# A change to a kernel

A Trainium2 kernel in raw Bass. Each change is traced through the code before it is run; then its result is given, and at the end why.

## The inputs

From the reference program:

~~~python
D_MODEL = 1024
BATCH = 1
SEQ = 256
DEPTH = 2
ATTN_WIDTH = D_MODEL // 2
HEAD_DIM = 64
N_ATTN_HEADS = ATTN_WIDTH // HEAD_DIM
DILATED_PATTERNS = ((128, 1), (512, 4), (2048, 16))
REL_BUCKETS = 32
REL_MAX_DISTANCE = 1024
SSM_WIDTH = D_MODEL - ATTN_WIDTH
SSM_GROUP = 16
SSM_GROUPS = SSM_WIDTH // SSM_GROUP
SSM_STATE = 64
STEP_MIN = 1e-3
STEP_MAX = 1e-1
PEER_HEADS = 8
PEER_KEYS = 128
PEER_EXPERTS = PEER_KEYS * PEER_KEYS
PEER_QUERY_DIM = 128
PEER_TOPK = 16
PEER_CHUNK = 128
EPS = 1e-6
NEG_INF = -1e30
kernel_name = "hybrid_dilated_attn_s5_peer_encoder"
_drawn_inputs = setup_inputs
def setup_inputs(seed: int = 0) -> dict:
    key = jax.random.key(seed)
    ks = jax.random.split(key, 24)
    f32 = jnp.float32
    def nrm(k, shape, scale):
        return jax.random.normal(k, shape, f32) * scale
    mix_in = 3 * ATTN_WIDTH + SSM_WIDTH
    ssm_shape = (DEPTH, 2, SSM_GROUPS, SSM_STATE)
    return {
        "x": nrm(ks[0], (BATCH, SEQ, D_MODEL), 1.0),
        "w_in": nrm(ks[1], (DEPTH, D_MODEL, mix_in), D_MODEL ** -0.5),
        "w_out": nrm(ks[2], (DEPTH, D_MODEL, D_MODEL), D_MODEL ** -0.5),
        "rel_bias": nrm(ks[3], (REL_BUCKETS, N_ATTN_HEADS), 0.5),
        "g_attn": 1.0 + nrm(ks[4], (DEPTH, ATTN_WIDTH), 0.05),
        "g_ssm": 1.0 + nrm(ks[5], (DEPTH, SSM_WIDTH), 0.05),
        "norm_mix": 1.0 + nrm(ks[6], (DEPTH, D_MODEL), 0.05),
        "norm_ffn": 1.0 + nrm(ks[7], (DEPTH, D_MODEL), 0.05),
        "lam_re": -0.5 + nrm(ks[8], ssm_shape, 0.01),
        "lam_im": math.pi * jnp.arange(SSM_STATE, dtype=f32) + nrm(ks[9], ssm_shape, 0.01),
        "log_step": jax.random.uniform(ks[10], (DEPTH, 2, SSM_GROUPS), f32,
                                       minval=math.log(STEP_MIN), maxval=math.log(STEP_MAX)),
        "b_re": nrm(ks[11], (DEPTH, 2, SSM_GROUPS, SSM_STATE, SSM_GROUP), (2 * SSM_GROUP) ** -0.5),
        "b_im": nrm(ks[12], (DEPTH, 2, SSM_GROUPS, SSM_STATE, SSM_GROUP), (2 * SSM_GROUP) ** -0.5),
        "c_re": nrm(ks[13], (DEPTH, 2, SSM_GROUPS, SSM_GROUP, SSM_STATE), (2 * SSM_STATE) ** -0.5),
        "c_im": nrm(ks[14], (DEPTH, 2, SSM_GROUPS, SSM_GROUP, SSM_STATE), (2 * SSM_STATE) ** -0.5),
        "d_skip": nrm(ks[15], (DEPTH, SSM_WIDTH), 1.0),
        "w_glu": nrm(ks[16], (DEPTH, SSM_WIDTH, 2 * SSM_WIDTH), SSM_WIDTH ** -0.5),
        "w_query": nrm(ks[17], (DEPTH, D_MODEL, PEER_HEADS * PEER_QUERY_DIM), D_MODEL ** -0.5),
        "sub_keys": nrm(ks[18], (DEPTH, 2, PEER_HEADS, PEER_KEYS, PEER_QUERY_DIM // 2),
                         (PEER_QUERY_DIM // 2) ** -0.5),
        "expert_u": nrm(ks[19], (DEPTH, PEER_EXPERTS, D_MODEL), D_MODEL ** -0.5),
        "expert_v": nrm(ks[20], (DEPTH, PEER_EXPERTS, D_MODEL), PEER_HEADS ** -0.5),
        "norm_final": 1.0 + nrm(ks[21], (D_MODEL,), 0.05),
    }
def setup_inputs(seed=0):
    import zlib
    import numpy as np
    out = dict(_drawn_inputs(seed))
    spreads = {}
    factors = {}
    for name, (base, spread) in spreads.items():
        noise = np.random.default_rng([zlib.crc32(name.encode()), seed]).standard_normal(out[name].shape)
        drawn = base * np.exp(spread * noise) if base else spread * noise
        out[name] = __import__('jax').numpy.asarray(drawn.astype(out[name].dtype))
    for name, factor in factors.items():
        out[name] = (out[name] * factor).astype(out[name].dtype)
    return out
~~~

## The kernel

This version passes the check below. Parts that the changes do not touch are left out, as marked.

~~~python
import concourse.bass as bass
from concourse import mybir
from contextlib import ExitStack
F32 = mybir.dt.float32
F32R = mybir.dt.float32r
U32 = mybir.dt.uint32
ALU = mybir.AluOpType
ACT = mybir.ActivationFunctionType
AX = mybir.AxisListType
P = 128
D = 1024
S = 256
DEPTH = 2
AW = 512
HD = 64
NH = 8
NQ = 4
DC = D // P
TT = S // P
NT = 8
PAIRS = NT // 2
PH = 8
PK = 128
# ... lines 24 to 33 left out
NCONST = 3 * P + 32
TOEP = 2 * S
HEAD_UPS = 6
EARLY = HEAD_UPS * PH
AHEAD = 8
HOT = 4
SLOTS = 6
BATCHES = 4
N_BATCH = S // HOT
EARLY_LD = EARLY // 4
U_LD = EARLY // 4 + (PK - EARLY) // 2
GATE_BANKS = 3
FREE_AHEAD = 3
RAW = AHEAD - FREE_AHEAD
SPLIT = PK - RAW
V_LD = EARLY_LD + (PK - EARLY) // 2
# ... lines 50 to 55 stand in the diff
            norm_final, ssm_par, ssm_b, ssm_c, consts, bucket_rows, out):
    ctx = ExitStack()
    with ctx:
        def sb(name, shape, dt=F32):
            return ctx.enter_context(nc.sbuf_tensor(name, shape, dt))
        def sem(name):
            return ctx.enter_context(nc.semaphore(name))
        cst = sb("cst", [P, NCONST])
        ident, antiident, iota = cst[:, 0:P], cst[:, P:2 * P], cst[:, 2 * P:3 * P]
        steps_ab = cst[:, 3 * P:3 * P + 32]
        iota16 = cst[:, 2 * P:2 * P + TOPK]
        gain = sb("gain", [P, 28])
        g_mix, g_ffn, g_cat, d_skip = gain[:, 0:8], gain[:, 8:16], gain[:, 16:24], gain[:, 24:28]
        tiny = sb("tiny", [P, 4])
        eps_c, half_pi_c, one_c = tiny[:, 0:1], tiny[:, 1:2], tiny[:, 2:3]
        apart = sb("apart", [P, HOT, PK])
# ... lines 72 to 76 left out
        v_hl = [sb(f"v_hl{i}", [P, 2, D], F32R) for i in range(2)]
        w_hl = [sb(f"w_hl{i}", [P, 2, S], F32R) for i in range(2)]
        u_raw = [sb(f"u_raw{i}", [P, DC, P]) for i in range(2)]
        v_raw_all = sb("v_raw", [P, 2 * D])
        v_raw = [v_raw_all[:, i * D:(i + 1) * D] for i in range(2)]
# ... lines 82 to 89 left out
        early_hl = [u_hl[0][:, :, :, :], u_hl[1][:, :, :, :]] + [
            v_hl[i][:, :, :].rearrange("p r (k n) -> p r k n", k=DC) for i in range(2)]
        iota_ps_cols = slice(S, S + PK)
        h_raw = v_hl[1][:, :, :].rearrange("p r n -> p (r n)").bitcast(F32).rearrange("p (k t) -> p k t", k=DC)
        early_raw = [u_raw[i][:, :, :].rearrange("p k n -> p (k n)") for i in range(2)] + v_raw
# ... lines 95 to 101 left out
        xs_f = take(TT * D)
        xs = xs_f.rearrange("p (a n) -> p a n", a=TT)
# ... lines 104 to 112 left out
        bias = bias_f.rearrange("p (h n) -> p h n", h=NH)
# ... lines 114 to 139 left out
        w_out_sb = arena[:, big:big + DC * D].rearrange("p (k n) -> p k n", k=DC)
        xn = arena[:, big + DC * D:big + DC * D + TT * D].rearrange("p (a n) -> p a n", a=TT)
# ... lines 142 to 150 left out
        stat = take(32)
# ... lines 152 to 158 left out
        assert big + DC * D + TT * D >= EARLY * S
# ... lines 160 to 180 left out
        xb = xs
        gfin = arena[:, TT * D:TT * D + D]
# ... lines 183 to 196 left out
        ps = ctx.enter_context(nc.psum_tensor("ps", [P, 8, 512], F32))
        toep_d = nc.dram_tensor("toep_scratch", [NH, TOEP], F32, kind="Internal")
        x_d = nc.dram_tensor("x_scratch", [P, TT * D], F32, kind="Internal")
# ... lines 200 to 210 left out
        s_layer = sem("s_layer")
        s_xsum = sem("s_xsum")
        s_rms = sem("s_rms")
# ... lines 214 to 220 left out
        s_coef = sem("s_coef")
# ... lines 222 to 272 left out
        s_hhi = sem("s_hhi")
        s_hlo = sem("s_hlo")
        s_hot1 = sem("s_hot1")
        s_hot2 = [sem(f"s_hot2_{i}") for i in range(2)]
        s_gated = sem("s_gated")
        s_hot_free = sem("s_hot_free")
        s_gmul = sem("s_gmul")
        s_gates = sem("s_gates")
        s_u_ld = [sem(f"s_u_ld{i}") for i in range(2)]
        s_v_ld = [sem(f"s_v_ld{i}") for i in range(2)]
        s_vu_ld = [sem(f"s_vu_ld{i}") for i in range(2)]
        s_uv_ld = [sem(f"s_uv_ld{i}") for i in range(2)]
        s_u_hi = sem("s_u_hi")
        s_v_hi = sem("s_v_hi")
        s_u_lo = sem("s_u_lo")
        s_v_lo = sem("s_v_lo")
# ... lines 289 to 294 stand in the diff
        s_xback = sem("s_xback")
        s_gfin = sem("s_gfin")
        s_fin = sem("s_fin")
        s_out = sem("s_out")
        block = ctx.enter_context(nc.Block())
        def col(ap, i, n=1):
            return ap[:, bass.ds(i, n)]
        def over(ap, n):
            return ap.unsqueeze(1).broadcast_to([ap.shape[0], n, ap.shape[1]])
        @block.sync
        def _(sp):
            sp.dma_start(par, ssm_par[0:1, :, :, :].rearrange("o p k n -> (o p) k n")).then_inc(s_par, 16)
            sp.dma_start(cst[:, :], consts).then_inc(s_const, 16)
            for a in range(TT):
                sp.dma_start(xs[:, a, :], x[a * P:(a + 1) * P, :]).then_inc(s_xin, 16)
            sp.wait_ge(s_relones, 1)
# ... lines 311 to 319 left out
            def load_w(it, kind, n, signal):
                sp.dma_start(w_slot[:, kind:kind + n, :, :],
                             w_in[bass.ds(it, 1), :, kind * D:(kind + n) * D].rearrange("o p n -> (o p) n")
# ... lines 323 to 332 left out
            def first_load(l, part):
# ... lines 334 to 339 left out
                else:
# ... lines 341 to 343 left out
                    sp.dma_start(bias, overlap).then_inc(s_bias, 16)
# ... lines 345 to 347 left out
            def layer(l, more):
                sp.wait_ge(s_layer, 1 + l)
                with sp.Fori(0, NQ - 1) as q:
# ... lines 351 to 367 left out
                for j in range(2):
                    sp.dma_start(w_out_sb[:, 4 * j:4 * j + 4, :],
                                 w_out[bass.ds(l, 1), :, 4 * j * D:(4 * j + 4) * D].rearrange("o p n -> (o p) n")
                                 .rearrange("p (k n) -> p k n", k=4)).then_inc(s_wout[j], 16)
                def first_u(k):
                    sp.dma_start(early_raw[k], expert_u[bass.ds(l * PK + k, 1), :, :]
# ... lines 374 to 392 left out
                def next_v(c, s):
                    sp.wait_ge(s_v_lo, l * PK + c - 1)
                    load_v(l, c, v_raw[s], s_v_ld[s])
                def early_v(c, k):
                    load_v(l, c, early_raw[k], s_vu_ld[k] if k < 2 else s_v_ld[k - 2])
                def early_u(c, k):
                    sp.dma_start(early_raw[k], expert_u[bass.ds(l * PK + c, 1), :, :]
# ... lines 400 to 408 left out
                with sp.Fori(0, PH // 2 - 1) as hp:
# ... lines 410 to 413 left out
                for c in range(EARLY, EARLY + FREE_AHEAD + 2):
                    sp.wait_ge(s_u_lo, l * SPLIT + c - (3 if c < EARLY + 2 else 1))
                    load_u(l, c, c % 2)
                    if c == EARLY + 1:
                        sp.wait_ge(s_u_mm, 2 + l * PK + EARLY)
                        sp.dma_start(h_raw, hT).then_inc(s_hraw, 16)
                for c in range(EARLY + FREE_AHEAD + 2, EARLY + AHEAD):
                    sp.wait_ge(s_u_mm, 2 + l * PK + c - 1)
                    load_u(l, c, c % 2)
                for s in range(2):
                    sp.wait_ge(s_u_mm, 2 + l * PK + EARLY + AHEAD - 1 + s)
                    early_v(s, s)
                sp.wait_ge(s_hot_free, 4 + (l + 1) * N_BATCH)
                early_v(2, 2)
                early_v(3, 3)
                with sp.Fori(0, EARLY // 4 - 1) as i:
                    for k in range(4):
                        sp.wait_ge(s_v_lo, l * PK + i * 4 + k + 1)
                        early_v(i * 4 + k + 4, k)
                for s in range(2):
                    sp.wait_ge(s_v_lo, l * PK + EARLY - 3 + s)
                    load_u(l, EARLY + AHEAD + s, s)
                for s in range(2):
                    next_v(EARLY + s, s)
                sp.wait_ge(s_wt, l * PK + PAR_READ)
                load_par(l + 1 if more else l)
                for j in range(8):
                    next_v(EARLY + j + 2, j % 2)
                    if j % 2:
                        next_u(WIDE_AT + 2 + j // 2, j // 2 % 2)
                    if j == 0:
                        sp.wait_ge(s_wt, l * PK + EARLY)
                        sp.dma_start(xs_f, x_d.ap()).then_inc(s_xback, 16)
                    elif more and j < 5:
                        if j == 1:
                            sp.wait_ge(s_wt, l * PK + W_READ)
                        first_load(l + 1, j - 1)
                def late_loads(i):
                    for s in range(2):
                        next_v(i * 2 + s + WIDE_AT + 2, s)
                        next_u(i * 2 + s + WIDE_AT + WIDE_AHEAD + 2, s)
                late_loads(0)
                sp.wait_ge(s_wt, l * PK + RAW_READ)
                load_c(l + 1 if more else l, raw_at)
                with sp.Fori(0, (WIDE - WIDE_AHEAD - 2) // 2 - 1) as i:
# ... lines 459 to 464 stand in the diff
                first_load(0, part)
# ... lines 466 to 476 stand in the diff
            pe.wait_ge(s_rel, 32)
            pe.matmul(ps[0:NH, 0, :], rel_sb, rows_sb, start=True, stop=True).then_inc(s_toep_mm, 1)
            AHEAD_BANK = (6, 6, 7, 7, 4, 4, 5, 5)
            AHEAD_HALF = (0, 1, 0, 1, 0, 1, 0, 1)
            def transposes(src, a, sem_done):
                for c in range(DC):
                    m = pe.transpose(ps[:, 2 * a + c // 4, (c % 4) * P:(c % 4 + 1) * P],
                                     src[:, a, c * P:(c + 1) * P], ident)
                    if c % 4 == 3:
                        m.then_inc(sem_done, 1)
            def keep_busy(n, bank):
                for _ in range(n):
                    pe.matmul(ps[:, bank, 0:S], ident, cst[:, 0:S], start=True, stop=True)
            with pe.Fori(0, DEPTH) as l:
                pe.wait_ge(s_toep_sb, 1)
                keep_busy(10, 7)
                for a in range(TT):
                    pe.wait_ge(s_xn, 4 * l + a + 1)
                    transposes(xn, a, s_tr)
# ... lines 496 to 610 left out
                def glu(a, ks, last=False):
# ... lines 612 to 616 left out
                    if last:
# ... lines 618 to 676 left out
                transposes(xn, 0, s_tr)
# ... lines 678 to 689 left out
                transposes(xn, 1, s_tr)
                def up(c, hl, bank, o):
# ... lines 692 to 697 left out
                    m.then_inc(s_u_mm, 1)
                def up_wide(c, hl, bank):
# ... lines 700 to 709 left out
                    high(DC - 1).then_inc(s_u_mm, 1)
# ... lines 711 to 713 left out
                def raw_chunk(n):
                    j, k = divmod(n, DC)
                    j += FREE_AHEAD
                    if k == 0:
                        pe.wait_ge(s_u_ld[j % 2], 16 * (l * U_LD + EARLY_LD + j // 2 + 1))
                        if j == FREE_AHEAD:
                            pe.wait_ge(s_hraw, 16 * (l + 1))
                        if j == 4:
                            pe.wait_ge(s_gelu, 2 + l * PK + EARLY)
                    o = AHEAD_HALF[j] * S
                    m = pe.matmul(ps[:, AHEAD_BANK[j], o:o + S], u_raw[j % 2][:, k, :], h_raw[:, k, :],
                                  start=(k == 0), stop=(k == DC - 1))
                    if k == DC - 1:
                        m.then_inc(s_u_mm, 1)
                def up_ahead(c, j, hl):
                    up(c, hl, AHEAD_BANK[j], AHEAD_HALF[j] * S)
                def down(c, s, first=False, last=False):
                    n = l * PK + c
                    pe.wait_ge(s_v_lo, n + 1)
                    pe.wait_ge(s_wt, n + 1)
                    terms = ((0, 0), (0, 1), (1, 0))
                    for a in range(TT):
                        for j, (wp, vp) in enumerate(terms):
                            for half in range(2):
# ... lines 738 to 743 stand in the diff
                    for k in range(DC):
                        m = pe.matmul(ps[:, 6, 0:S], wq_slot[s][:, k, :], hT[:, k, :],
                                      start=(k == 0), stop=(k == DC - 1))
                    m.then_inc(s_q, 1)
                def head_scores(h, s):
                    ih = l * PH + h
                    pe.wait_ge(s_qh, ih + 1)
                    pe.wait_ge(s_sc_sb, 1 + ih)
                    for half in range(2):
                        for a in range(TT):
                            m = pe.matmul(ps[:, half, a * PK:(a + 1) * PK],
                                          qh[half * 64:half * 64 + 64, a * P:(a + 1) * P],
                                          key_slot[half * 64:half * 64 + 64, s, :], start=True, stop=True)
                    m.then_inc(s_sc, 1)
                def head(h, s, following, nth):
                    for j in range(HEAD_UPS):
                        up_early(h * HEAD_UPS + j, (s * HEAD_UPS + j) % 4)
                        if following and j == 2:
                            query(h + 1, 1 - s, nth)
# ... lines 763 to 767 left out
                with pe.Fori(0, PH // 2 - 1) as hp:
# ... lines 769 to 772 left out
                up_ahead(EARLY, 0, early_hl[0])
                up_ahead(EARLY + 1, 1, early_hl[1])
# ... lines 775 to 777 left out
                        m = pe.transpose(ps[:, 2 + k // 2, (k % 2) * S + a * P:(k % 2) * S + (a + 1) * P],
                                         sel[:, k, a, :, :].rearrange("p h j -> p (h j)"), ident)
                m.then_inc(s_seltr, 1)
                up_ahead(EARLY + 2, 2, early_hl[2])
                pe.wait_ge(s_selT, l + 1)
                chunk = 0
                for t in range(N_BATCH):
                    b, batch = t % BATCHES, l * N_BATCH + t
                    pe.wait_ge(s_gates, batch + 2)
                    pe.wait_ge(s_gated, batch + 1)
                    pe.wait_ge(s_hot2[t % 2], l * (N_BATCH // 2) + t // 2 + 1)
                    for j in range(HOT):
                        m = pe.matmul(ps[:, t % GATE_BANKS, j * P:(j + 1) * P], hot2[t % BATCHES][:, j, :].bitcast(F32),
                                      hot1[b][:, j, :], start=True, stop=True)
                    m.then_inc(s_hot_free, 1)
                    if t % 5 < 4 and chunk < RAW * DC:
                        raw_chunk(chunk)
                        chunk += 1
                assert chunk == RAW * DC
                down(0, 0, first=True)
                down(1, 1)
                with pe.Fori(0, EARLY // 2 - 1) as i:
                    for s in range(2):
                        down(i * 2 + s + 2, s)
                for j in range(AHEAD):
                    c = EARLY + j
                    down(c, j % 2)
                    if j % 2:
                        pe.wait_ge(s_gelu, 2 + l * PK + c + 1)
                        up_wide(WIDE_AT + j // 2, early_hl[j // 2 % 2], AHEAD_BANK[j])
                with pe.Fori(0, (WIDE - WIDE_AHEAD) // 4) as i:
                    for j in range(4):
                        c = i * 4 + j + WIDE_AT
                        down(c, j % 2)
                        pe.wait_ge(s_pre_late, l * WIDE + i * 4 + j + 1)
                        up_wide(c + WIDE_AHEAD, early_hl[j % 2], AHEAD_BANK[2 * j])
                for c in range(PK - WIDE_AHEAD, PK):
                    down(c, c % 2, last=(c == PK - 1))
        @block.scalar
        def _(act):
# ... lines 818 to 827 left out
            def step_powers(l):
                act.wait_ge(s_p2, l + 1)
                act.activation(sm[:, 3, :], sm[:, 2, :], ACT.Exp)
                act.activation(sm[:, 9, :], sm[:, 7, :], ACT.Sin, scale=TWO_PI_BELOW)
                act.activation(sm[:, 8, :], sm[:, 7, :], ACT.Abs)
                act.drain()
                act.activation(sm[:, 10, :], sm[:, 8, :], ACT.Sin, scale=-TWO_PI_BELOW, bias=half_pi_c)\
# ... lines 835 to 842 left out
            def squares(src, n, j, scratch):
                return act.activation(scratch[:, 0:n], src, ACT.Square, accum_out=stat[:, j:j + 1])
            with act.Fori(0, DEPTH) as l:
                table_of(ACT.Sqrt)
                for a in range(TT):
                    act.wait_ge(s_xsum, l * TT + a + 1)
                    act.wait_ge(s_xin, 16 * (a + 1))
                    squares(xs[:, a, :], D, a, turn_f)
                    act.drain()
                    act.activation(stat[:, 2 + a:3 + a], stat[:, a:a + 1], ACT.Sqrt, bias=eps_c,
                                   scale=1.0 / D).then_inc(s_rms, 1)
                table_of(ACT.Sin)
                def angles(g):
# ... lines 856 to 859 left out
                    act.activation(tab[:, 0, tiles, :], tab[:, 0, tiles, :], ACT.Sin, scale=TWO_PI_BELOW)
                    act.activation(tab[:, 1, tiles, :], tab[:, 1, tiles, :], ACT.Sin, scale=-TWO_PI_BELOW,
                                   bias=half_pi_c).then_inc(s_tab, 1)
# ... lines 863 to 869 left out
                def copy_qk(q):
                    act.wait_ge(s_proj, 3 + 3 * (l * NQ + q) + 2)
                    act.activation(qT, ps[:, 1, 0:S], ACT.Copy, scale=HD ** -0.5)
# ... lines 873 to 878 left out
                def exps(q, head):
                    act.wait_ge(s_max, (l * NQ + q) * 2 + head + 1)
                    for a in range(TT):
                        s = 2 * head + a
                        m = act.activation(probs[:, s, :], ps[:, SCORE_BANK[head], a * S:(a + 1) * S], ACT.Exp,
                                           bias=stat[:, 8 + s:9 + s], accum_out=stat[:, 12 + s:13 + s])
# ... lines 885 to 901 left out
                for q in range(NQ):
                    more = q + 1 < NQ
                    angles(q * PAIRS + 3)
                    if more:
# ... lines 906 to 910 left out
                    if more:
                        angles(q * PAIRS + 4)
                    copy_probs(q, 0)
                    if more:
# ... lines 915 to 917 left out
                    if more:
# ... lines 919 to 925 left out
                act.activation(stat[:, 20:22], stat[:, 16:18], ACT.Sqrt, bias=eps_c, scale=1.0 / AW)\
                    .then_inc(s_rms, 1)
# ... lines 928 to 932 left out
                table_of(ACT.Sqrt)
# ... lines 934 to 937 left out
                act.activation(stat[:, 22:24], stat[:, 18:20], ACT.Sqrt, bias=eps_c, scale=1.0 / AW)\
                    .then_inc(s_rms, 1)
                def high_u(c, s, nth):
                    act.wait_ge(s_u_ld[s], 16 * (l * U_LD + nth + 1))
                    act.wait_ge(s_u_mm, 2 + l * PK + c - 1)
                    act.activation(u_hl[s][:, 0, :, :], u_raw[s][:, :, :], ACT.Copy).then_inc(s_u_hi, 1)
                def high_early(c, k, nth, free=True):
                    if k < 2:
                        act.wait_ge(s_u_ld[k], 16 * (l * U_LD + nth + 1))
                    else:
                        act.wait_ge(s_uv_ld[k - 2], 16 * (l * EARLY_LD + nth + 1))
                    if free:
                        act.wait_ge(s_u_mm, 2 + l * PK + c - 3)
                    act.activation(early_hl[k][:, 0, :, :], early_raw[k].rearrange("p (k n) -> p k n", k=DC),
                                   ACT.Copy).then_inc(s_u_hi, 1)
                def high_ahead(j):
                    act.wait_ge(s_u_ld[j % 2], 16 * (l * U_LD + EARLY_LD + j // 2 + 1))
                    act.wait_ge(s_u_mm, 2 + l * PK + EARLY + j - 3)
                    act.activation(early_hl[j % 4][:, 0, :, :], u_raw[j % 2][:, :, :], ACT.Copy).then_inc(s_u_hi, 1)
                act.wait_ge(s_u_mm, 2 + l * PK)
                high_early(0, 0, 0, False)
                high_early(1, 1, 0, False)
                table_of(ACT.Sqrt)
                for a in range(TT):
                    act.wait_ge(s_x1, TT * l + a + 1)
                    squares(xs[:, a, :], D, a, probs_f)
                    act.drain()
                    act.activation(stat[:, 2 + a:3 + a], stat[:, a:a + 1], ACT.Sqrt, bias=eps_c,
                                   scale=1.0 / D).then_inc(s_rms, 1)
# ... lines 967 to 969 left out
                def high_v(c, s, raw, signal, nth):
                    act.wait_ge(signal, 16 * nth)
                    act.wait_ge(s_v_mm, 2 + l * PK + c - 1)
                    act.activation(v_hl[s][:, 0, :], raw, ACT.Copy).then_inc(s_v_hi, 1)
                def gelu_early(c, s):
                    act.drain()
                    act.wait_ge(s_u_mm, 2 + l * PK + c + 1)
# ... lines 977 to 979 left out
                def gelu(c, j):
                    n = l * PK + c
                    if j % 2 == 0:
                        act.wait_ge(s_u_mm, 2 + n + 2)
# ... lines 984 to 995 left out
                def head(h, s, following, nth, last=False):
                    for j in range(HEAD_UPS):
                        c, k = h * HEAD_UPS + j, s * HEAD_UPS + j
                        if not last or j < HEAD_UPS - 3:
                            high_early(c + 3, (k + 3) % 4, nth + (k + 3) // 4)
# ... lines 1001 to 1011 left out
                with act.Fori(0, PH // 2 - 1) as hp:
                    head(hp * 2, 0, True, hp * 3)
                    head(hp * 2 + 1, 1, True, hp * 3)
                head(PH - 2, 0, True, 3 * PH // 2 - 3)
                head(PH - 1, 1, False, 3 * PH // 2 - 3, last=True)
                act.wait_ge(s_topd, l + 1)
                act.activation(sel[:, 2, :, :, :], sel[:, 2, :, :, :], ACT.Exp).then_inc(s_gexp, 1)
                act.wait_ge(s_seltr, l + 1)
                act.activation(ps[:, 3, iota_ps_cols], iota, ACT.Copy)
                act.activation(sel_T[:, 0:2, :], ps[:, 2, :].rearrange("p (k t) -> p k t", k=2), ACT.Copy)
                act.activation(sel_T[:, 2, :], ps[:, 3, 0:S], ACT.Copy).then_inc(s_selT, 1)
                def hot_squares(t):
                    if t > 1:
                        act.wait_ge(s_hot2[1], l * (N_BATCH // 2) + t // 2)
                    for j in range(HOT):
                        o = t * HOT + j
                        act.activation(apart[:, j, :], iota, ACT.Square, scale=-1.0, bias=sel_T[:, 1, o:o + 1])
                def hot_second(t):
                    act.drain()
# ... lines 1031 to 1036 stand in the diff
                hot_squares(3)
                for t in range(N_BATCH):
                    if t % 2 == 0 and t + 3 < N_BATCH:
                        hot_second(t + 3)
                    if t % 2 and t + 4 < N_BATCH:
                        hot_squares(t + 4)
                    if t == 0:
                        act.wait_ge(s_hraw, 16 * (l + 1))
                    act.wait_ge(s_gmul, l * N_BATCH + t + 1)
# ... lines 1046 to 1059 stand in the diff
                def late_v(c, s, nth):
                    high_v(c, s, v_raw[s], s_v_ld[s], l * V_LD + EARLY_LD + nth + 1)
                for j in range(AHEAD):
                    if j % 2 == 0:
                        gelu(EARLY + j, j)
                        gelu(EARLY + j + 1, j + 1)
                    late_v(EARLY + j, j % 2, j // 2)
                    if j % 2:
                        high_u(WIDE_AT + j // 2, j // 2 % 2, EARLY_LD + AHEAD // 2 + j // 4)
                    if j == 0:
                        act.wait_ge(s_wt, l * PK + PAR_READ)
                        step_sizes(l + 1)
                    if j == 3:
                        step_powers(l + 1)
                    if j >= AHEAD - 2:
                        gelu_wide(j - AHEAD + 2, j % 2)
                with act.Fori(0, (WIDE - WIDE_AHEAD) // 4) as i:
                    for j in range(4):
                        late_v(i * 4 + j + WIDE_AT, j % 2, i * 2 + j // 2 + AHEAD // 2)
                        high_u(i * 4 + j + WIDE_AT + WIDE_AHEAD, j % 2,
                               i * 2 + j // 2 + EARLY_LD + (AHEAD + WIDE_AHEAD) // 2)
                        gelu_wide(i * 4 + j + 2, j % 2)
                for j in range(WIDE_AHEAD):
                    n = WIDE - WIDE_AHEAD + j
                    late_v(WIDE_AT + n, j % 2, AHEAD // 2 + n // 2)
# ... lines 1085 to 1097 stand in the diff
            dve.memset(fence[:, :], 0.0)
            dve.memset(eps_c, EPS)
            dve.memset(one_c, 1.0)
            dve.memset(half_pi_c, HALF_PI).then_inc(s_memset, 1)
            dve.sem_inc(s_hot_free, 4)
            dve.sem_inc(s_gates, 4)
            for counter in (s_u_mm, s_v_mm, s_gelu, s_pp, s_drive):
                dve.sem_inc(counter, 2)
            for counter in (s_outc, s_outs):
                dve.sem_inc(counter, SLOTS)
            dve.sem_inc(s_proj, 3)
            dve.sem_inc(s_xsum, TT)
            dve.sem_inc(s_y, 4)
            dve.sem_inc(s_bu, NT)
            for counter in (s_layer, s_qk_sb, s_v_sb, s_attn, s_pT, s_pv, s_ysum, s_yT,
                            s_ptr, s_sc, s_sc_sb, s_sc_used):
                dve.sem_inc(counter, 1)
            def tt(o, a, b, op):
                return dve.tensor_tensor(o, a, b, op)
# ... lines 1117 to 1122 left out
            def step_angles(l):
# ... lines 1124 to 1129 left out
                dve.tensor_scalar(whole, turns, ROUND, ROUND, ALU.add, ALU.subtract)
# ... lines 1131 to 1140 left out
            def fine_angles(part):
                if part == 0:
                    dve.drain()
                    dve.tensor_scalar(sm[:, 11, :], sm[:, 6, :], GRID14, GRID14, ALU.add, ALU.subtract)
                    dve.drain()
                    tt(sm[:, 12, :], sm[:, 6, :], sm[:, 11, :], ALU.subtract)
                    dve.drain()
                    tt(angle, wide(11), ab, ALU.mult)
                if part == 1:
                    dve.drain()
                    dve.tensor_scalar(angle_t, angle, ROUND, ROUND, ALU.add, ALU.subtract)
                    dve.drain()
                    tt(angle, angle, angle_t, ALU.subtract)
# ... lines 1154 to 1162 left out
            def coefficients(l, part):
# ... lines 1164 to 1173 left out
                if part == 1:
                    dve.drain()
                    dve.reciprocal(den, den)
# ... lines 1177 to 1183 left out
                if part == 2:
                    dve.drain()
                    tt(f_im, f_im, tmp, ALU.subtract)
# ... lines 1187 to 1191 left out
                    dve.tensor_scalar(nf_im, f_im, -1.0, None, ALU.mult).then_inc(s_coef, 1)
# ... lines 1193 to 1198 left out
            with dve.Fori(0, DEPTH) as l:
                def normed(a, count):
                    dve.wait_ge(s_rms, count)
                    dve.reciprocal(stat[:, 4 + a:5 + a], stat[:, 2 + a:3 + a])
                    dve.drain()
                    dve.tensor_scalar(xn[:, a, :], xs[:, a, :], stat[:, 4 + a:5 + a], None, ALU.mult)\
# ... lines 1205 to 1216 left out
                def block_turns(g):
# ... lines 1218 to 1237 left out
                    dve.tensor_scalar(tab[:, 1, tiles, :], turns_ps, ROUND, ROUND, ALU.add, ALU.subtract)
                    dve.drain()
                    tt(tab[:, 0, tiles, :], turns_ps, tab[:, 1, tiles, :], ALU.subtract).then_inc(s_turns, 1)
# ... lines 1241 to 1260 left out
                def row_max(q, head):
                    dve.wait_ge(s_score, (l * NQ + q) * 2 + head + 1)
                    dve.tensor_reduce(stat[:, 8 + 2 * head:10 + 2 * head],
                                      ps[:, SCORE_BANK[head], :].rearrange("p (a n) -> p a n", a=TT), AX.X, ALU.max,
                                      negate=True).then_inc(s_max, 1)
                def attn_out(q):
                    dve.wait_ge(s_pv, 1 + l * NQ + q + 1)
                    dve.reciprocal(stat[:, 24:28], stat[:, 12:16])
                    dve.drain()
                    for s in range(4):
                        m = dve.tensor_scalar(attn[:, s % 2, (q * 2 + s // 2) * HD:(q * 2 + s // 2 + 1) * HD],
                                              ps[:, 2, s * HD:(s + 1) * HD], stat[:, 24 + s:25 + s], None,
# ... lines 1273 to 1312 left out
                dve.wait_ge(s_rms, 6 * l + 3)
                dve.reciprocal(stat[:, 20:22], stat[:, 20:22])
                dve.drain()
                for a in range(TT):
                    dve.tensor_scalar(mixn[:, a, 0:AW], attn[:, a, :], stat[:, 20 + a:21 + a], None, ALU.mult)\
# ... lines 1318 to 1326 left out
                def add_x(a, half):
                    dve.wait_ge(s_wo, 4 * l + 2 * a + half + 1)
                    o = xs[:, a, half * 512:(half + 1) * 512]
# ... lines 1330 to 1332 left out
                def low_h(a):
                    dve.wait_ge(s_hhi, TT * l + a + 1)
                    cols = slice(a * P, (a + 1) * P)
                    tt(h_hl[:, 1, :, cols], hT[:, :, cols], h_hl[:, 0, :, cols].bitcast(F32), ALU.subtract)\
# ... lines 1337 to 1341 left out
                dve.wait_ge(s_rms, 6 * l + 4)
                dve.reciprocal(stat[:, 22:24], stat[:, 22:24])
                dve.drain()
                for a in range(TT):
                    dve.tensor_scalar(mixn[:, a, AW:D], ssm[:, a, :], stat[:, 22 + a:23 + a], None, ALU.mult)\
# ... lines 1347 to 1373 left out
                with dve.Fori(0, PH) as h:
# ... lines 1375 to 1392 left out
                    tt(sel[:, 2, :, bass.ds(h, 1), :].rearrange("p a o j -> p a (o j)"), top,
                       top[:, :, 0:1].broadcast_to([P, TT, TOPK]), ALU.subtract)
# ... lines 1395 to 1411 left out
                dve.reciprocal(gsum, gsum)
                dve.drain()
                tt(sel[:, 2, :, :, :], sel[:, 2, :, :, :], gsum.unsqueeze(3).broadcast_to([P, TT, PH, TOPK]),
                   ALU.mult).then_inc(s_sel, 1)
                def hot_firsts(t):
                    dve.wait_ge(s_hot_free, l * N_BATCH + t + 2)
                    tt(hot1_pair[t % BATCHES // 2], ps[:, 3, iota_ps_cols].unsqueeze(1).broadcast_to([P, 2 * HOT, PK]),
                       sel_T[:, 0, t * HOT:(t + 2) * HOT].unsqueeze(2).broadcast_to([P, 2 * HOT, PK]),
                       ALU.is_equal).then_inc(s_hot1, 2)
                def hot_second(t):
                    if t % 2 == 0:
                        dve.wait_ge(s_hot_free, l * N_BATCH + t + 1)
                        tt(hot2[t % BATCHES], ps[:, 3, iota_ps_cols].unsqueeze(1).broadcast_to([P, HOT, PK]),
                           sel_T[:, 1, t * HOT:(t + 1) * HOT].unsqueeze(2).broadcast_to([P, HOT, PK]),
                           ALU.is_equal).then_inc(s_hot2[0], 1)
                def gate_early(t):
                    dve.wait_ge(s_hot_free, BATCHES + l * N_BATCH + t + 1)
# ... lines 1429 to 1434 stand in the diff
                hot_second(1)
                dve.wait_ge(s_gelu, 2 + l * PK + EARLY)
                for t in range(N_BATCH):
                    if t + 2 < N_BATCH:
                        if t % 2 == 0:
# ... lines 1440 to 1449 stand in the diff
                        .then_inc(s_u_lo, 1)
                def weights_early(c, s):
                    dve.wait_ge(s_v_mm, 2 + l * PK + c - 1)
                    g = gates[:, bass.ds(c, 1), :].rearrange("p o t -> p (o t)")
                    dve.tensor_scalar(w_hl[s][:, 0, :], g, 1.0, None, ALU.mult)
                    dve.drain()
                    tt(w_hl[s][:, 1, :], g, w_hl[s][:, 0, :].bitcast(F32), ALU.subtract).then_inc(s_wt, 1)
                def weights(c, s):
                    n = l * PK + c
                    dve.wait_ge(s_gelu, 2 + n + 1)
                    dve.wait_ge(s_v_mm, 2 + n - 1)
                    g = gates[:, bass.ds(c, 1), :].rearrange("p o t -> p (o t)")
                    tt(w_hl[s][:, 0, :], act_w[:, s, :], g, ALU.mult)
                    tt(act_w[:, s, :], act_w[:, s, :], g, ALU.mult)
                    dve.drain()
# ... lines 1465 to 1474 stand in the diff
                    dve.wait_ge(s_wt, l * PK + WIDE_AT + n - 1)
                    dve.wait_ge(s_u_mm, 2 + l * PK + WIDE_AT + n + 1)
                    dve.tensor_reduce(act_w[:, s, :], ps[:, bank, :].rearrange("p (r t) -> p t r", r=2), AX.X, ALU.add)                        .then_inc(s_pre_late, 1)
                for j in range(AHEAD):
                    weights(EARLY + j, j % 2)
                    low_v(EARLY + j, j % 2, v_raw[j % 2])
                    if j % 2:
                        low_u(WIDE_AT + j // 2, j // 2 % 2)
                    if j >= AHEAD - 2:
                        pre_wide(j - AHEAD + 2, j % 2, WIDE_BANK[j - AHEAD + 2])
                    if j == 1:
                        step_angles(l + 1)
                    if j in (2, 3, 4, 5):
                        fine_angles(j - 2)
                    if j in (5, 6, 7):
                        coefficients(l + 1, j - 5)
                with dve.Fori(0, (WIDE - WIDE_AHEAD) // 4) as i:
                    for j in range(4):
                        c = i * 4 + j + WIDE_AT
                        weights(c, j % 2)
                        low_v(c, j % 2, v_raw[j % 2])
                        low_u(c + WIDE_AHEAD, j % 2)
                        pre_wide(i * 4 + j + 2, j % 2, WIDE_BANK[(j + 2) % 4])
                for j in range(WIDE_AHEAD):
                    n = WIDE - WIDE_AHEAD + j
                    weights(WIDE_AT + n, j % 2)
# ... lines 1501 to 1510 stand in the diff
                        if half and a + 1 < TT:
                            m.then_inc(s_xsum, 1)
# ... lines 1513 to 1526 stand in the diff
                return pool.tensor_tensor(o, a, b, op)
            def low_early(l, c, k):
                pool.wait_ge(s_u_hi, l * SPLIT + c + 1)
                tt(early_hl[k][:, 1, :, :], early_raw[k].rearrange("p (k n) -> p k n", k=DC),
                   early_hl[k][:, 0, :, :].bitcast(F32), ALU.subtract).then_inc(s_u_lo, 1)
            def low_ahead(l, j):
                pool.wait_ge(s_u_hi, l * SPLIT + EARLY + j + 1)
                tt(early_hl[j % 4][:, 1, :, :], u_raw[j % 2][:, :, :],
                   early_hl[j % 4][:, 0, :, :].bitcast(F32), ALU.subtract).then_inc(s_u_lo, 1)
            def c_terms(l, raw, tmp):
                pool.wait_ge(s_coef, l + 1)
                pool.wait_ge(s_c_ld, 16 * (l + 1))
                tt(fence[:, 3:4], fence[:, 4:5], fence[:, 4:5], ALU.add)
                for half in range(2):
                    tiles = slice(half * 2 * NT, (half + 1) * 2 * NT)
                    def f(i):
                        return sm[:, i, tiles].unsqueeze(2).broadcast_to([P, 2 * NT, 32])
                    cre, cim, c = raw[:, tiles, 0, :], raw[:, tiles, 1, :], c_half[half]
# ... lines 1545 to 1548 left out
                    tt(c[:, 0, :, :], tmp[:, 0, :, :], tmp[:, 1, :, :], ALU.subtract)
                    tt(c[:, 1, :, :], tmp[:, 1, :, :], tmp[:, 0, :, :], ALU.subtract)
# ... lines 1551 to 1558 left out
            with pool.Fori(0, DEPTH) as l:
                def drives(q, n):
# ... lines 1561 to 1563 left out
                    tt(z[:, 1, :], z[:, 1, :], turn2[:, s, 0, :], ALU.subtract).then_inc(s_drive, 1)
# ... lines 1565 to 1580 left out
                with pool.Fori(0, EARLY_LD) as i:
# ... lines 1582 to 1586 left out
                for t in range(N_BATCH):
                    pool.wait_ge(s_hot1, l * N_BATCH + t + 1)
# ... lines 1589 to 1593 left out
def kernel(x, w_in, w_out, rel_bias, g_attn, g_ssm, norm_mix, norm_ffn, lam_re, lam_im, log_step,
           b_re, b_im, c_re, c_im, d_skip, w_glu, w_query, sub_keys, expert_u, expert_v, norm_final):
# ... lines 1596 to 1599 left out
    L = DEPTH
# ... lines 1601 to 1605 left out
    a_w_out = lay(w_out, (L, DC, P, D), (0, 2, 1, 3), (L, P, DC * D))
    a_w_glu = lay(w_glu, (L, 4, P, D), (0, 2, 1, 3), (L, P, 4 * D))
# ... lines 1608 to 1610 left out
    a_v = lay(expert_v, (L, PK, PK, D), (0, 1, 2, 3), (L * PK, PK, D))
# ... lines 1612 to 1644 left out
    ins = {
        "x_in": np.ascontiguousarray(np.asarray(x).reshape(S, D)), "w_in": a_w_in, "w_out": a_w_out,
        "w_glu": a_w_glu, "w_query": a_w_query, "keys": a_keys, "expert_u": a_u, "expert_v": a_v,
        "rel_bias": np.ascontiguousarray(rel_bias), "gains": a_gain,
        "norm_final": np.ascontiguousarray(norm_final), "ssm_par": a_par, "ssm_b": a_b, "ssm_c": a_c,
# ... lines 1650 to 1654 left out
    args.append(nc.dram_tensor("out_x", (S, D), F32, kind="ExternalOutput").ap())
    encoder(nc, *args)
    r = run_bass_kernel_spmd(nc, [{f"in_{k}": a for k, a in ins.items()}], core_ids=[0])
    return r.results[0]["out_x"].reshape(1, S, D)
~~~

## The check

Each version is built for the chip and then run in the instruction-level simulator with its race detector on. The run must end, and the outputs must be finite and agree with the reference within bounds. A version can fail by a data race, a semaphore race, a deadlock, NaN or inf, wrong values, a read of memory that it has not written, or a refusal by the build. The simulator fills memory that was never written with NaN and refuses most reads of bytes that still belong to an earlier tile.

## Change 1, to the kernel above

~~~diff
--- before.py
+++ after.py
@@ -50,6 +50,7 @@
 WIDE_AT = EARLY + AHEAD
 WIDE = PK - WIDE_AT
 WIDE_AHEAD = 4
+FIRST_V = (N_BATCH - 4, N_BATCH - 2)
 assert HOT * BATCHES * PK == 2 * D
 assert EARLY % 8 == 0 and AHEAD == 2 * WIDE_AHEAD and (WIDE - WIDE_AHEAD) % 4 == 0
 def encoder(nc, x, w_in, w_out, w_glu, w_query, keys, expert_u, expert_v, rel_bias, gains,
@@ -289,6 +290,7 @@
         s_u_mm = sem("s_u_mm")
         s_hraw = sem("s_hraw")
         s_v_mm = sem("s_v_mm")
+        s_first_half = sem("s_first_half")
         s_gelu = sem("s_gelu")
         s_pre_late = sem("s_pre_late")
         s_wt = sem("s_wt")
@@ -459,6 +461,9 @@
                     late_loads(i + 1)
                 for c in range(PK - WIDE_AHEAD, PK):
                     next_v(c, c % 2)
+                if not more:
+                    sp.wait_ge(s_coef, l + 2)
+                    sp.dma_start(gfin, norm_final.partition_broadcast(P)).then_inc(s_gfin, 16)
             first_load(0, 0)
             load_c(0, first_c)
             for part in range(1, 4):
@@ -466,11 +471,10 @@
             with sp.Fori(0, DEPTH - 1) as l:
                 layer(l, True)
             layer(DEPTH - 1, False)
-            sp.wait_ge(s_layer, 1 + DEPTH)
-            sp.dma_start(gfin, norm_final.partition_broadcast(P)).then_inc(s_gfin, 16)
-            sp.wait_ge(s_fin, 1)
-            sp.dma_start(out.rearrange("(a p) n -> p a n", p=P), xn).then_inc(s_out, 16)
-            sp.wait_ge(s_out, 16)
+            for a in range(TT):
+                sp.wait_ge(s_fin, a + 1)
+                sp.dma_start(out[a * P:(a + 1) * P, :], xn[:, a, :]).then_inc(s_out, 16)
+            sp.wait_ge(s_out, 16 * TT)
         @block.tensor
         def _(pe):
             pe.wait_ge(s_const, 16)
@@ -738,6 +742,8 @@
                                 m = pe.matmul(ps[:, 2 * a + half, :], w_hl[s][:, wp, a * P:(a + 1) * P],
                                               v_hl[s][:, vp, half * 512:(half + 1) * 512],
                                               start=(first and j == 0), stop=(last and j == 2))
+                        if last and a == 0:
+                            m.then_inc(s_first_half, 1)
                     m.then_inc(s_v_mm, 1)
                 def query(h, s, nth):
                     pe.wait_ge(s_wq[s], 32 * (l * (PH // 2) + nth + 1))
@@ -1031,6 +1037,11 @@
                     act.wait_ge(s_hot_free, l * N_BATCH + t + 1)
                     act.activation(hot2[t % BATCHES], apart[:, :, :], ACT.Relu, scale=-1.0, bias=one_c)\
                         .then_inc(s_hot2[1], 1)
+                def high_early_v(c, k, nth):
+                    if k < 2:
+                        high_v(c, k % 2, early_raw[k], s_vu_ld[k], l * EARLY_LD + nth + 1)
+                    else:
+                        high_v(c, k % 2, early_raw[k], s_v_ld[k - 2], l * V_LD + nth + 1)
                 act.drain()
                 hot_squares(1)
                 hot_second(1)
@@ -1046,14 +1057,15 @@
                     act.activation(gates[:, EARLY:PK, t * HOT:(t + 1) * HOT],
                                    ps[:, t % GATE_BANKS, :].rearrange("p (t c) -> p c t", c=PK)[:, EARLY:PK, :],
                                    ACT.Copy).then_inc(s_gates, 1)
+                    if t in FIRST_V:
+                        act.wait_ge(s_u_mm, 2 + l * PK + EARLY + AHEAD)
+                        high_early_v(FIRST_V.index(t), FIRST_V.index(t), 0)
                 act.wait_ge(s_hot_free, 4 + (l + 1) * N_BATCH)
-                act.wait_ge(s_u_mm, 2 + l * PK + EARLY + AHEAD)
-                with act.Fori(0, EARLY // 4) as i:
+                high_early_v(2, 2, 0)
+                high_early_v(3, 3, 0)
+                with act.Fori(0, EARLY // 4 - 1) as i:
                     for k in range(4):
-                        if k < 2:
-                            high_v(i * 4 + k, k % 2, early_raw[k], s_vu_ld[k], l * EARLY_LD + i + 1)
-                        else:
-                            high_v(i * 4 + k, k % 2, early_raw[k], s_v_ld[k - 2], l * V_LD + i + 1)
+                        high_early_v(i * 4 + k + 4, k, i + 1)
                 def gelu_wide(n, s):
                     act.wait_ge(s_pre_late, l * WIDE + n + 1)
                     act.activation(act_w[:, s, :], act_w[:, s, :], ACT.Gelu).then_inc(s_gelu, 1)
@@ -1085,13 +1097,14 @@
                     if j < 2:
                         gelu_wide(n + 2, j % 2)
             table_of(ACT.Sqrt)
-            act.wait_ge(s_layer, 1 + DEPTH)
             for a in range(TT):
+                act.wait_ge(s_xsum, DEPTH * TT + a + 1)
                 if a:
                     act.drain()
                 squares(xs[:, a, :], D, a, turn_f)
-            act.drain()
-            act.activation(stat[:, 2:4], stat[:, 0:2], ACT.Sqrt, bias=eps_c, scale=1.0 / D).then_inc(s_rms, 1)
+                act.drain()
+                act.activation(stat[:, 2 + a:3 + a], stat[:, a:a + 1], ACT.Sqrt, bias=eps_c,
+                               scale=1.0 / D).then_inc(s_rms, 1)
         @block.vector
         def _(dve):
             dve.memset(rel_sb, 1.0).then_inc(s_relones, 1)
@@ -1429,6 +1442,10 @@
                     place = gates[:, 0:EARLY, t * HOT:(t + 1) * HOT]
                     tt(place, place, ps[:, t % GATE_BANKS, :].rearrange("p (t c) -> p c t", c=PK)[:, 0:EARLY, :],
                        ALU.mult).then_inc(s_gmul, 1)
+                def low_v(c, s, raw):
+                    dve.wait_ge(s_v_hi, l * PK + c + 1)
+                    tt(v_hl[s][:, 1, :], raw, v_hl[s][:, 0, :].bitcast(F32), ALU.subtract)\
+                        .then_inc(s_v_lo, 1)
                 dve.wait_ge(s_selT, l + 1)
                 hot_firsts(0)
                 hot_second(0)
@@ -1440,10 +1457,9 @@
                             hot_firsts(t + 2)
                         hot_second(t + 2)
                     gate_early(t)
-                def low_v(c, s, raw):
-                    dve.wait_ge(s_v_hi, l * PK + c + 1)
-                    tt(v_hl[s][:, 1, :], raw, v_hl[s][:, 0, :].bitcast(F32), ALU.subtract)\
-                        .then_inc(s_v_lo, 1)
+                    if t - 1 in FIRST_V:
+                        c = FIRST_V.index(t - 1)
+                        low_v(c, c, early_raw[c])
                 def low_u(c, s):
                     dve.wait_ge(s_u_hi, l * SPLIT + c - RAW + 1)
                     tt(u_hl[s][:, 1, :, :], u_raw[s][:, :, :], u_hl[s][:, 0, :, :].bitcast(F32), ALU.subtract)\
@@ -1465,10 +1481,15 @@
                     tt(w_hl[s][:, 1, :], act_w[:, s, :], w_hl[s][:, 0, :].bitcast(F32), ALU.subtract)\
                         .then_inc(s_wt, 1)
                 dve.drain()
-                with dve.Fori(0, EARLY // 4) as i:
+                weights_early(0, 0)
+                weights_early(1, 1)
+                for k in range(2, 4):
+                    weights_early(k, k % 2)
+                    low_v(k, k % 2, early_raw[k])
+                with dve.Fori(0, EARLY // 4 - 1) as i:
                     for k in range(4):
-                        weights_early(i * 4 + k, k % 2)
-                        low_v(i * 4 + k, k % 2, early_raw[k])
+                        weights_early(i * 4 + k + 4, k % 2)
+                        low_v(i * 4 + k + 4, k % 2, early_raw[k])
                 dve.wait_ge(s_gates, 4 + (l + 1) * N_BATCH)
                 dve.memset(fence[:, 2:3], 0.0)
                 def pre_wide(n, s, bank):
@@ -1501,10 +1522,13 @@
                     low_v(WIDE_AT + n, j % 2, v_raw[j % 2])
                     if j < 2:
                         pre_wide(n + 2, j % 2, WIDE_BANK[(n + 2) % 4])
-                dve.wait_ge(s_v_mm, 2 + (l + 1) * PK)
                 dve.wait_ge(s_xback, 16 * (l + 1))
                 dve.wait_ge(s_c, 2 * (l + 2))
                 for a in range(TT):
+                    if a == 0:
+                        dve.wait_ge(s_first_half, l + 1)
+                    else:
+                        dve.wait_ge(s_v_mm, 2 + (l + 1) * PK)
                     for half in range(2):
                         o = xs[:, a, half * 512:(half + 1) * 512]
                         m = tt(o, o, ps[:, 2 * a + half, :], ALU.add)
@@ -1513,14 +1537,13 @@
                 m.then_inc(s_xsum, 1)
                 dve.wait_ge(s_xsum, (l + 2) * TT)
                 dve.memset(fence[:, 2:3], 0.0).then_inc(s_layer, 1)
-            dve.wait_ge(s_rms, 6 * DEPTH + 1)
-            dve.reciprocal(stat[:, 4:6], stat[:, 2:4])
             dve.wait_ge(s_gfin, 16)
-            dve.drain()
             for a in range(TT):
-                m = dve.scalar_tensor_tensor(xn[:, a, :], xs[:, a, :], stat[:, 4 + a:5 + a], gfin,
-                                             ALU.mult, ALU.mult)
-            m.then_inc(s_fin, 1)
+                dve.wait_ge(s_rms, 6 * DEPTH + a + 1)
+                dve.reciprocal(stat[:, 4 + a:5 + a], stat[:, 2 + a:3 + a])
+                dve.drain()
+                dve.scalar_tensor_tensor(xn[:, a, :], xs[:, a, :], stat[:, 4 + a:5 + a], gfin,
+                                         ALU.mult, ALU.mult).then_inc(s_fin, 1)
         @block.gpsimd
         def _(pool):
             def tt(o, a, b, op):
~~~

### Trace

1. The hunks, in order.
- `FIRST_V` = (60, 62), since `N_BATCH` = 256 // 4 = 64.
- New semaphore `s_first_half`.
- SP: the `gfin` load moves into `layer(l, False)` behind `s_coef`. The output leaves in two DMAs.
- PE `down`: the last chunk signals after a = 0.
- ACT: `high_early_v`. V chunks 0 and 1 are rounded inside the batch loop at t = 60 and 62, and the Fori loses one trip.
- ACT tail: waits `s_xsum` per a, with one Sqrt per a.
- DVE: `low_v` moves up and runs at t = 61 and 63. The early loop is peeled, and the x add for a = 0 waits `s_first_half`.
- DVE tail: per-a normalisation with one `s_fin` each.

2. `s_first_half`. The guard `last and a == 0` holds for c = 127 only. The named `m` is the last matmul of a = 0, in bank 1. The Trainium skill states that matmuls complete in program order, so banks 0 and 1 are final at the signal. The counts are 1 and 2, and DVE waits for l + 1. PE then writes banks 2 and 3 while DVE reads banks 0 and 1, which are different banks. For a = 1 the old wait `2 + (l + 1) * PK` remains. This closes.

3. Could layer 1 start too early on the first half? ACT waits `s_xsum` ≥ 3 and squares `xs[:, 0, :]`, while DVE adds a = 1 into another slice. PE transposes a = 0 into banks 0 and 1 only after its own downs and after `s_xn`, and DVE read those banks before that. The `s_c` wait stays ahead of both adds. This closes.

4. The tail. `s_xsum` starts at 2 and gains 2 per layer: 5 after a = 0 of layer 1, 6 at the end. ACT waits for 5 and 6. `s_rms` reaches 12 over two layers, and DVE waits for 13 and 14, one per Sqrt. ACT drains between each square and its Sqrt. `s_fin` becomes 1 and 2, and `s_out` 32. These match.

5. `gfin`. SP waits `s_coef` ≥ 3. The count is 1 before layer 0, 2 in layer 0 and 3 in layer 1, raised by `coefficients(l + 1, 2)` at j = 7, so it is reachable. The target, arena columns 2048 to 3071, is disjoint from `xs`. Whether it touches what `c_terms` still reads depends on arena lines that are left out. The old code let it run beside the final squares.

6. Chunk 0 of V on ACT, t = 60. `act.wait_ge(s_u_mm, 2 + l * PK + EARLY + AHEAD)` needs 58 in layer 0. The 40 raw chunks go out at `t % 5 < 4`, the last at t = 48, so PE gets there without the later batches. SP loads `early_v(0, 0)` at `s_u_mm` ≥ 57 and `early_v(1, 1)` at 58, ahead of its `s_hot_free` wait. The semaphore `s_vu_ld[0]` is awaited at 16. No cycle exists here.

7. Does the write to `v_hl` hit a live reader? `v_hl[0]` is `early_hl[2]`, read by `up_ahead(EARLY + 2, ...)` before the batches. `v_hl[1]` holds `h_raw`, read through t = 48. The `s_u_mm` wait of 58 covers both. The hot buffers' placement is left out. `hot_firsts(0)` has no wait on that third up, so the passing code cannot have had hot1 in `v_hl[0]`.

8. DVE against ACT. At t = 61 DVE runs `gate_early(61)`, then `low_v(0, ...)` waits `s_v_hi` ≥ 1, raised by ACT after its t = 60 copy, which needs only `s_gmul` 61. At t = 63 it waits `s_v_hi` ≥ 2, raised after ACT's t = 62 copy, which needs `s_gmul` 63. Both are met, so there is no deadlock.

9. The peeled loops. ACT takes 0, 1, 2, 3, then 11 trips of four, chunks 4 to 47. The first trip waits `s_vu_ld[0]` ≥ 32 and the last (i = 10) ≥ 192 = 16 * 12. DVE takes the same set. `high_v` for chunk 2 waits `s_v_mm` ≥ 3, which is down(0), and that needs `s_v_lo` 1 and `s_wt` 1. Reachable.

10. The old placement also carried an order: PE's `down(0, 0, first=True)` overwrites banks 0 to 3, and the batches' gates lie in bank `t % GATE_BANKS`. Which line now holds down(0) behind ACT's last copies? `down` waits `s_v_lo` ≥ n + 1 and `s_wt` ≥ n + 1. Before the change, `s_v_lo` 1 came from `low_v(0)`, behind `s_v_hi` 1, behind `high_v(0)`, issued by ACT after all 64 copies. Now `s_v_hi` 1 is raised at ACT's t = 60, and `s_v_lo` 1 at DVE's t = 61.

11. The other wait, `s_wt` 1, comes from `weights_early(0, 0)`. On DVE it follows `gate_early(63)` and `low_v(1)`, and the latter waits `s_v_hi` 2, raised by ACT after the t = 62 copy. That orders the copies up to t = 62: bank 60 % 3 = 0, 61 % 3 = 1, 62 % 3 = 2. For t = 63 the bank is 0. ACT copies `ps[:, 0, :]` after `s_gmul` 64 and signals only `s_gates` 68.

12. Who waits for that signal? PE's batch 63 waits `s_gates` ≥ 65, satisfied by the t = 60 copy. DVE's `dve.wait_ge(s_gates, 4 + (l + 1) * N_BATCH)` stands after the early loop. `weights_early` waits only for `s_v_mm`. `dve.drain()` concerns DVE alone. Between PE's last batch and down(0) only `assert chunk == RAW * DC` stands. So ACT's read of bank 0 at t = 63 and PE's first matmul of down(0) into bank 0, all quadrants, have no order.

13. Could timing hide it? After `s_v_hi` 2, DVE does a 1024-element subtraction and then the weights of chunk 0, while ACT copies 80 * 4 = 320 elements. The copy probably ends first, but nothing enforces that. The Trainium skill asks for semaphore guards on PSUM by bank and quadrant, and says a TensorE write against a ScalarE read there is a collision. A detector that follows semaphores sees an unordered read and write.

14. Weighing. The counters and the output path balance, and no cycle was found. The `gfin` load stays open on unseen lines. The unordered pair in step 12 is on printed lines and occurs in every layer, first in layer 0. If timing keeps the two apart, values come out right, so a reported race is the expected failure. Forecast: a data race on PSUM bank 0 between ACT's gate copy of batch 63 and PE's down(0).

Verdict before the run: it fails with a data race (chance of passing: 14 in 100).

### Result

The version failed with a data race.

~~~text
PsumBankConflict: PSUM bank conflict (core 0): PE WRITE(ps) and the earlier Activation READ(ps) both use PSUM bank 0, partitions 0-31, and nothing orders them: the earlier instruction is Activation instruction #527 and engine PE is only synchronized with Activation instructions through #526.
Prior Instruction I-5588 : ACT Activation wait:S[s_gmul]>=R[Activation_tmp_5561] out=[dt.float32@arena_set+12540:[[32768, 128], [256, 80], [1, 4]]] in=[dt.float32@ps_set+48:[[4096, 128], [1, 80], [128, 4]], 0, 1, 0] func=ActivationFunctionType.Copy  update:S[s_gates]++1
Current Instruction I-3520 :  PE Matmult wait:S[s_wt]>=R[PE_tmp_3516] out=[dt.float32@ps_set:[[4096, 128], [1, 512]]] in=[dt.float32r@v_hl0_set:[[2048, 128], [1, 512]], dt.float32r@w_hl0_set:[[512, 128], [1, 128]]] start_tensor_calc=True stop_tensor_calc=False tile_size=(128, 128) tile_position=(0, 0) 
~~~

## Trying a fix

Step 12 found it: Activation I-5588, the copy raising `s_gates` (#527), reads PSUM bank 0; PE I-3520 is the first matmul of `down(0, 0, first=True)`, ordered only through #526. A repair must put that matmul behind the last `s_gates` increment, while the early V rounding stays.

~~~diff
--- before.py
+++ after.py
@@ -801,4 +801,5 @@
                         chunk += 1
                 assert chunk == RAW * DC
+                pe.wait_ge(s_gates, 4 + (l + 1) * N_BATCH)
                 down(0, 0, first=True)
                 down(1, 1)
~~~

`s_gates` starts at 4 and gains 64 per layer, so the new wait, 68 and then 132, needs every gate copy, including t = 63. That copy needs `s_gmul` and PE's batch 63, both ahead of the wait, so no cycle arises. The next layer's increments follow PE's own later batches. What remains open is the earlier `gfin` load, whose neighbours in the arena are left out and which the first stop may have hidden. A pass is likely. Chance of passing: 86 in 100.

The patched version passed the check.

The run confirms that the wait orders `down(0, 0, first=True)` behind ACT's copy of t = 63; the patched version was not run on a chip. It cures the fault and gives up only the overlap of the first down matmuls with that copy. The early V rounding and every other part of the change stay. The same `s_gates` wait on DVE before `weights_early(0, 0)` would also serve, through `s_wt`.

## Why change 1 failed

The deciding rule is the Trainium skill's, from its PSUM page: accesses by two engines to one bank and quadrant must be ordered. Before the change, ACT's program order gave that order, since `high_v` for chunk 0 stood after all 64 gate copies. It raises `s_v_hi`, DVE's `low_v` for chunk 0 waits for that and raises `s_v_lo`, and `down(0)` waits for `s_v_lo`. The page measures a TensorE write with a ScalarE read as a collision with error status and bad reads, so on a chip the run would be at risk of both whenever the two overlap; whether they overlap in time was not measured.

The trace in hindsight. Steps 10 to 12 decided it: the lost order behind `high_v`, then bank 63 % 3 = 0 against a PE wait of 65 where the copy raises 68.

Step 5 left the `gfin` load open on left-out arena lines. The patched version keeps that load unchanged and the check raised no report, which settles it for the simulator only. Step 7's placement of the hot buffers was inferred from a missing wait, with their lines left out. Step 13's timing estimate was not measured.

To carry over. When the first work of a later phase is hoisted into a loop that drains PSUM on another engine, recount which of the loop's last copies the next TensorE write into those banks still waits for, through every semaphore it awaits.
